# A change to a kernel

A Trainium2 kernel in raw Bass. Each change is traced through the code before it is run; then its result is given, and at the end why.

## The inputs

From the reference program:

~~~python
D_MODEL = 1024
BATCH = 1
SEQ = 512
DEPTH = 2
ROPE_THETA = 10000.0
NORM_EPS = 1e-6
BRANCH_W = D_MODEL // 2
N_BRANCH = 3
GLA_HEADS = 4
GLA_DV = BRANCH_W // GLA_HEADS
GLA_DK = GLA_DV // 2
GLA_RANK = 16
GLA_TAU = 16.0
GLA_CHUNK = 64
GLA_QK_W = GLA_HEADS * GLA_DK
DIFF_HEADS = 4
DIFF_D = BRANCH_W // (2 * DIFF_HEADS)
DIFF_QK_W = DIFF_HEADS * 2 * DIFF_D
DIFF_QBLOCK = 128
DIL_HEADS = 8
DIL_HD = BRANCH_W // DIL_HEADS
DIL_W = DIL_HEADS * DIL_HD
DIL_PATTERNS = ((128, 1), (512, 4), (2048, 16))
DIL_QBLOCK = 64
IN_SPLITS = (
    GLA_QK_W, GLA_QK_W, BRANCH_W, BRANCH_W, GLA_RANK, GLA_RANK,
    DIFF_QK_W, DIFF_QK_W, BRANCH_W, BRANCH_W,
    DIL_W, DIL_W, BRANCH_W, BRANCH_W,
    N_BRANCH * D_MODEL,
)
IN_COLS = sum(IN_SPLITS)
kernel_name = "hybrid_gla_diff_dilated_encoder"
_drawn_inputs = setup_inputs
def setup_inputs(seed: int = 0) -> dict:
    key = jax.random.key(seed)
    ks = jax.random.split(key, 12)
    nrm = jax.random.normal
    return {
        "x": nrm(ks[0], (BATCH, SEQ, D_MODEL), jnp.float32),
        "norm_g": 1.0 + 0.02 * nrm(ks[1], (DEPTH, D_MODEL), jnp.float32),
        "w_in": nrm(ks[2], (DEPTH, D_MODEL, IN_COLS), jnp.float32) * D_MODEL ** -0.5,
        "gla_gate_up": nrm(ks[3], (DEPTH, 2, GLA_RANK, GLA_QK_W), jnp.float32) * GLA_RANK ** -0.5,
        "gla_gate_b": 0.02 * nrm(ks[4], (DEPTH, 2, GLA_QK_W), jnp.float32),
        "gla_norm_g": 1.0 + 0.02 * nrm(ks[5], (DEPTH, GLA_DV), jnp.float32),
        "diff_lambda": 0.1 * nrm(ks[6], (DEPTH, 4, DIFF_D), jnp.float32),
        "diff_norm_g": 1.0 + 0.02 * nrm(ks[7], (DEPTH, 2 * DIFF_D), jnp.float32),
        "w_branch": nrm(ks[8], (DEPTH, N_BRANCH, BRANCH_W, D_MODEL), jnp.float32) * BRANCH_W ** -0.5,
        "w_out": nrm(ks[9], (DEPTH, D_MODEL, D_MODEL), jnp.float32) * D_MODEL ** -0.5,
        "final_norm_g": 1.0 + 0.02 * nrm(ks[10], (D_MODEL,), jnp.float32),
    }
def setup_inputs(seed=0):
    import zlib
    import numpy as np
    out = dict(_drawn_inputs(seed))
    spreads = {}
    factors = {'gla_gate_b': 8.0, 'gla_norm_g': 6.054, 'diff_norm_g': 8.0, 'final_norm_g': 2.918}
    for name, (base, spread) in spreads.items():
        noise = np.random.default_rng([zlib.crc32(name.encode()), seed]).standard_normal(out[name].shape)
        drawn = base * np.exp(spread * noise) if base else spread * noise
        out[name] = __import__('jax').numpy.asarray(drawn.astype(out[name].dtype))
    for name, factor in factors.items():
        out[name] = (out[name] * factor).astype(out[name].dtype)
    return out
~~~

## The kernel

This version passes the check below. Parts that the changes do not touch are left out, as marked.

~~~python
import math
from contextlib import ExitStack
import numpy as np
import concourse.bass as bass
from concourse import mybir
F32 = mybir.dt.float32
F32R = mybir.dt.float32r
U32 = mybir.dt.uint32
ACT = mybir.ActivationFunctionType
ALU = mybir.AluOpType
AX_X = mybir.AxisListType.X
P = 128
DEPTH, S, D = 2, 512, 1024
KT = D // P
# ... lines 15 to 20 left out
HD = 64
THETA, EPS = 10000.0, 1e-6
PATTERNS = ((128, 1), (512, 4), (2048, 16))
TAU = 16.0
TILES = ["v0", "v1", "v2", "v3", "a", "bq", "bk", "cq", "ck", "ag", "bg", "cg", "m0", "m1", "m2", "m3", "m4", "m5"]
NT = len(TILES)
T = {name: n for n, name in enumerate(TILES)}
UNIT_TILES = TILES[4:]
GU = 3 + len(UNIT_TILES)
ROWS_LAYER = 1 + NG * GU + 12 + 8
BRANCH_ROW, OUT_ROW = 1 + NG * GU, 1 + NG * GU + 12
RAW = 3
LOADS_FIRST = [len([n for n in range(4) if (n + 1) % RAW == s]) for s in range(RAW)]
LOADS_GROUP = [len(range(s, GU, RAW)) for s in range(RAW)]
LOADS_LAYER = [LOADS_FIRST[s] + NG * LOADS_GROUP[s] + len([c for c in range(3, 20) if (c + 2) % RAW == s]) for s in range(RAW)]
assert sum(LOADS_LAYER) == ROWS_LAYER
SLOT = [1, 2, 0, 3, 0, 1, 2, 3, 0, 1, 2, 3, 0, 1, 2, 0, 3]
VALUES = ["bv", "cv", "av"]
assert len(SLOT) == GU and (GU - 3) % RAW == 2
# ... lines 40 to 45 stand in the diff
BY_PE = [u for u in range(12) if u not in VIA]
PAIRS = len(VIA) // 2
FILLERS = ["cg", "m0", "m1", "m2", "m3", "m4", "m5"]
BY_DVE = ["ag", "bg", "cg"]
BY_ACT = [n for n in TILES if n not in BY_DVE]
C_GA, C_GD, C_LI, C_DL, NPAR = 0, 1, 2, 4, 260
class Signal:
    def __init__(self, sem, per, credit=0):
        self.sem, self.per, self.credit = sem, per, credit
    def at(self, n, k):
        return self.sem, n * self.per + (self.credit + k)
class Chain:
    def __init__(self, eng, steps, n):
        self.eng, self.steps, self.n, self.k = eng, steps, n, 0
    def did(self, ins):
        ins.then_inc(self.steps.sem, 1)
        self.k += 1
        return self.k
    def need(self, k):
        self.eng.wait_ge(*self.steps.at(self.n, k))
    def last(self):
        self.need(self.k)
    def close(self):
        assert self.k == self.steps.per, (self.k, self.steps.per)
def arrival(n):
    if n < 4:
        return (n + 1) % RAW, 0, n // RAW + 1
    if n < 4 + GU:
        s = (n - 4) % RAW
        return s, LOADS_GROUP[s], LOADS_FIRST[s] + (n - 4) // RAW + 1
# ... lines 76 to 81 stand in the diff
    return 4 if u < 3 else T[UNIT_TILES[u - 3]] + 1
def q_of(n, head):
    return 6 * n + head
def high_of(n, head):
    return 6 * n + 2 + head
def low_of(n, head):
    return 6 * n + 4 + head
def steps_of_weights():
    return sum(2 if u in VIA else 3 for u in range(4)) + sum(1 for u in range(4, 12) if u not in VIA)
def unit_of(j):
    return j // 2 if j < 8 else j - 4
def build(nc, x_d, w_d, par_d, up_d, gain_d, cos_d, sin_d, lmask_d, cmask_d, gmask_d, ident_d, out_d, gate_d, xkeep_d, turned_d):
    with ExitStack() as ctx:
        def sb(name, shape, dt=F32):
            return ctx.enter_context(nc.sbuf_tensor(name, shape, dt))
        def bank(name):
            return ctx.enter_context(nc.psum_tensor(name, [P, S], F32))
        def sig(name, per, credit=0):
            return Signal(ctx.enter_context(nc.semaphore(name)), per, credit)
# ... lines 101 to 115 left out
        mean = sb("mean", [P, P], F32R)
# ... lines 117 to 124 left out
        raw_w = sb("raw_w", [P, RAW, 8, P])
# ... lines 126 to 140 left out
        sq_high, sq_low = yl[:, 8, :], yl[:, 9, :]
        low = sb("low", [P, S], F32R)
        att = sb("att", [P, 2, S])
        state = sb("state", [P, NC, DV])
        yh = sb("yh", [P, 3 * NG, S], F32R)
        six = sb("six", [P, 6, S])
        probs, sneg = six[:, 0:4, :], six[:, 4:6, :]
        gates = six[:, :, :].rearrange("p (n g) s -> p n g s", n=2)
        w = sb("w", [P, 2, S])
        za = w
        gstage = sb("gstage", [P, 2, S])
        cos = sb("cos", [P, S])
        sin = sb("sin", [P, S])
        cmask = sb("cmask", [P, S])
        lmask = sb("lmask", [P, 2 * S - P])
        gmask = sb("gmask", [P, 2, P], U32)
        proj = [bank("proj0"), bank("proj1")]
        score = [bank("score0"), bank("score1")]
# ... lines 159 to 165 stand in the diff
        s_up = sig("s_up", 16)
        loaded = [sig(f"loaded{s}", 16 * LOADS_LAYER[s]) for s in range(RAW)]
        s_init = sig("s_init", 0)
        s_passed = sig("s_passed", 0)
        tile_done = sig("tile_done", LAYER_TILES, LAYER_TILES)
        xsum_done = sig("xsum_done", 1)
        xpart_done = sig("xpart_done", KT)
        rturn_done = sig("rturn_done", 1)
        gate_done = sig("gate_done", 1)
        glaatt_done = sig("glaatt_done", 1)
        kturn_done = sig("kturn_done", 1)
        upd_done = sig("upd_done", 1)
        score_done = sig("score_done", 16)
        turn_done = sig("turn_done", len(BY_PE))
        out_done = sig("out_done", 5)
        act_free = sig("act_free", len(BY_ACT) * NG, 2)
        xsq_done = sig("xsq_done", KT)
        xr_done = sig("xr_done", 1)
# ... lines 184 to 209 left out
        low_ready = sig("low_ready", 1)
        up_rounded = sig("up_rounded", 1)
        up_ready = sig("up_ready", 1)
        ul_ready = sig("ul_ready", KT)
        xacc_done = sig("xacc_done", KT - 2, 2 - KT)
        t_ready = sig("t_ready", KT)
        hl_ready = sig("hl_ready", KT)
        cum_ready = sig("cum_ready", 1)
        a_read = sig("a_read", 1)
        b_rotated = sig("b_rotated", 1)
        b_parts = sig("b_parts", 1)
        att_ready = sig("att_ready", 1)
        state_ready = sig("state_ready", 1)
        max_ready = sig("max_ready", 16)
        w_ready = sig("w_ready", len(BY_PE))
        rs_ready = sig("rs_ready", len(VIA))
        turned_32 = sig("turned_32", len(VIA))
        y_read = sig("y_read", 3, 1)
# ... lines 228 to 233 stand in the diff
        z_read = sig("z_read", 24, 6)
        mixed = sig("mixed", 8, 2)
        dve_mix = sig("dve_mix", 24)
        x_ready = sig("x_ready", 8, 8)
        out_ready = sig("out_ready", 5)
        std_done = sig("std_done", 1)
        inv_done = sig("inv_done", 1)
        spread = sig("spread", 2)
        split_done = sig("split_done", ROWS_LAYER, RAW)
        yh_ab = sig("yh_ab", 2 * NG)
        c_rotated = sig("c_rotated", 1)
        c_parts = sig("c_parts", 1)
        pool_grp = sig("pool_grp", 3)
        out_pool = sig("out_pool", 3)
        pool_high = sig("pool_high", ROWS_LAYER)
        s_blank = sig("s_blank", 0)
        sent = [sig(f"sent{m}", 16) for m in range(PAIRS)]
        back = sig("back", PAIRS * 64)
# ... lines 252 to 265 left out
        halves = [slice(0, S // 2), slice(S // 2, S)]
        last_out, last_mean = [proj[1], score[0]], [mbank, turn[0]]
        last_r, last_r_copied = [turn[1], obank], [score[1], proj[0]]
        def low_rank_raw():
            return raw_w[:, arrival(0)[0], 0:2, :].rearrange("p a c -> p (a c)")
# ... lines 271 to 276 left out
        def rows_of(head):
            return slice(HD * head, HD * head + HD)
# ... lines 279 to 283 left out
            return t.rearrange("p n s -> p (n s)").rearrange("p (c k n j) -> p k c n j", c=4, k=QB, n=2)[:, :, :, n, :]
        def paired(t):
            return t.rearrange("p k s -> p (k s)").rearrange("p (m k e) -> p m k e", m=2, k=QB)
        def pair_buffer(m):
            return group[:, 8:10, :] if m == 1 else w
        def by_token(t, b):
            pair = t[:, 2 * P * (b // 2):2 * P * (b // 2) + 2 * P]
            return pair.rearrange("p (a n j) -> p a n j", a=4, n=2)[:, :, b % 2, :]
        def tokens(t, b):
            return t[:, P * b:P * b + P].rearrange("p (a j) -> p a j", a=4)
        def weights_used(G, u):
            return turned_32.at(G, VIA.index(u) + 1) if u in VIA else w_ready.at(G, BY_PE.index(u) + 1)
        def w_free(G, u):
            if u in VIA:
                m = VIA.index(u) // 2
                return sent[m - 2].at(G, 16) if m >= 2 else turn_done.at(G, len([n for n in BY_PE if n < u]))
            return turn_done.at(G, BY_PE.index(u - 2) + 1)
        def apart(eng):
            eng.sem_inc(s_passed.sem, 1)
# ... lines 303 to 311 stand in the diff
            def send(G, m):
                sp.wait_ge(*turned_32.at(G, 2 * m + 2))
                sp.dma_start(turned_d[m, :, :, :].rearrange("x p j -> p x j"), pair_buffer(m)[:, :, :].rearrange("p n s -> p (n s)").rearrange(
                    "p (x j) -> p x j", j=64)).then_inc(sent[m].sem, 16)
            def bring(G, m):
                u = VIA[2 * m]
                if u == 4:
                    sp.wait_ge(*c_parts.at(G, 1))
                    apart(sp)
                sp.wait_ge(*sent[m].at(G, 16))
                weights = paired(wt1 if u < 8 else wt)
                for c in range(4):
                    sp.dma_start(weights[32 * c:32 * c + 32, u % 4 // 2, :, :].rearrange("i k (a j) -> i (k a) j", j=64),
                                 turned_d[m, QB * c:QB * c + QB, :, :].rearrange("x (a i) j -> i (x a) j", i=32)).then_inc(back.sem, 16)
            for L in range(DEPTH):
                for n in range(RAW if L == 0 else 0, RAW + 1):
                    sp.wait_ge(*split_done.at(L, n + 1 - RAW))
                    if n:
                        unit(L, n, arrival(n)[0])
                    else:
                        sp.dma_start(low_rank_raw(), w_d[L * ROWS_LAYER, :, 0:2 * P]).then_inc(loaded[arrival(0)[0]].sem, 16)
                sp.wait_ge(*y_read.at(L * NG, 0))
                sp.dma_start(par[:, :], par_d[L, :, 0:C_DL]).then_inc(s_par.sem, 16)
                sp.wait_ge(*gstored[0].at(L * NG, 0))
                sp.dma_start(gstage[:, 0, 0:4 * HD], par_d[L, :, C_DL:NPAR]).then_inc(s_par.sem, 16)
                if L:
                    sp.wait_ge(*x_ready.at(L, 0))
                    sp.dma_start(xkeep_d, x[:, :, :]).then_inc(x_kept.sem, 16)
                with sp.Fori(0, NG) as i:
                    sp.wait_ge(*soft_ready.at(L * NG + i, 0))
                    sp.dma_start(up[:, :], up_d[L * NG + i, :, :]).then_inc(s_up.sem, 16)
                    for j in range(GU):
                        last = 4 + j - RAW if j >= RAW else 4 + max(n for n in range(GU) if n % RAW == j) - GU
                        sp.wait_ge(*split_done.at(L, i * GU + (last + 1)))
                        unit(L, i * GU + (4 + j), arrival(4 + j)[0])
# ... lines 347 to 351 left out
                for row in range(BRANCH_ROW + RAW, ROWS_LAYER):
                    sp.wait_ge(*split_done.at(L, row - RAW + 1))
                    unit(L, row, arrival(row)[0])
                    if row == BRANCH_ROW + 8:
                        sp.wait_ge(*tile_done.at(L, BRANCH_TILE + 1))
                        if L:
                            sp.wait_ge(*x_kept.at(0, 16))
                        sp.dma_start(x[:, :, :], xkeep_d if L else x_d).then_inc(x_back.sem, 16)
            for h, cols in enumerate(halves):
                for k, n in ((3, 2), (0, 2), (5, 2), (7, 1), (2, 1)):
                    if k >= 3:
                        sp.wait_ge(*out_ready.at(h, k + n - 3))
                    else:
                        sp.wait_ge(*out_pool.at(h, k + n))
                    sp.dma_start(out_d[:, k:k + n, cols], y[:, k:k + n, cols]).then_inc(s_out.sem, 16)
            sp.wait_ge(*s_out.at(0, 16 * 10))
        @block.gpsimd
        def _(pool):
            pool.sem_inc(split_done.sem, RAW)
            pool.memset(wh[:, OUT_SLOT[0], :, 4 * RANK:P].bitcast(F32), 0.0).then_inc(s_blank.sem, 1)
            pool.wait_ge(*s_blank.at(0, 1))
            def split_high(L, i, n, slot, free):
                s, per_group, count = arrival(n)
                src = raw_w[:, s, :, :]
                pool.wait_ge(*loaded[s].at(L, 16 * (i * per_group + count)))
                pool.wait_ge(*tile_done.at(L, free))
                apart(pool)
                pool.tensor_scalar(wh[:, slot, :, :], src, 1.0, 1.0, ALU.mult, ALU.mult).then_inc(pool_high.sem, 1)
            def split_low(L, i, n, slot):
                src = raw_w[:, arrival(n)[0], :, :]
                pool.wait_ge(*pool_high.at(L, i * GU + (n + 1)))
                apart(pool)
                for k in range(0, KT, KT // 2):
                    half = slice(k, k + KT // 2)
                    ins = pool.tensor_tensor(wl[:, slot, half, :], src[:, half, :], wh[:, slot, half, :].bitcast(F32), ALU.subtract)
                ins.then_inc(split_done.sem, 1)
            def split(L, i, n, slot, free):
                split_high(L, i, n, slot, free)
                split_low(L, i, n, slot)
            for L in range(DEPTH):
                pool.wait_ge(*loaded[arrival(0)[0]].at(L, 16 * arrival(0)[2]))
                pool.wait_ge(*tile_done.at(L, OUT_TILE + 5 - LAYER_TILES))
                apart(pool)
                high_cols, low_cols = slice(0, 2 * RANK), slice(2 * RANK, 4 * RANK)
                low_rank_src = low_rank_raw().rearrange("p (k c) -> p k c", k=KT)
                pool.tensor_scalar(wh[:, OUT_SLOT[0], :, high_cols], low_rank_src, 1.0, 1.0, ALU.mult, ALU.mult).then_inc(pool_high.sem, 1)
                pool.wait_ge(*pool_high.at(L, 1))
                apart(pool)
                pool.tensor_tensor(wh[:, OUT_SLOT[0], :, low_cols], low_rank_src,
                                   wh[:, OUT_SLOT[0], :, high_cols].bitcast(F32), ALU.subtract).then_inc(split_done.sem, 1)
# ... lines 402 to 411 stand in the diff
                split(L, 0, 4, SLOT[3], 1)
                def tiles(i):
                    G = L * NG + i
                    grp = Chain(pool, pool_grp, G)
                    for u in range(4, GU):
                        if u == 3 + UNIT_TILES.index("m1"):
                            pool.wait_ge(*swapped.at(G, 2 * 64))
                            apart(pool)
                            grp.did(pool.tensor_tensor(raw[:, :, :], raw[:, :, :], cos[:, :].unsqueeze(1).to_broadcast([P, 2, S]), ALU.mult))
                            grp.did(pool.tensor_tensor(rot[:, :, :], rot[:, :, :], sin[:, :].unsqueeze(1).to_broadcast([P, 2, S]), ALU.mult))
                            grp.last()
                            apart(pool)
                            pool.tensor_tensor(raw[:, :, :], raw[:, :, :], rot[:, :, :], ALU.add).then_inc(c_rotated.sem, 1)
                        if u == 3 + UNIT_TILES.index("m2"):
                            pool.wait_ge(*qk_high.at(G, 4))
                            pool.wait_ge(*split_done.at(L, i * GU + (u + 1)))
                            apart(pool)
                            grp.did(low_parts(pool, raw, 1, 0))
# ... lines 430 to 448 left out
                        for k in range(2 * NG):
                            pool.tensor_scalar(yh[:, k, :], y[:, k, :], 1.0, 1.0, ALU.mult, ALU.mult).then_inc(yh_ab.sem, 1)
                    last = (NG - 1) * NT + 1 + freed_by(GU - 4 + c) if c < BRANCH_SLOTS else BRANCH_TILE + 2 * (c - BRANCH_SLOTS + 1)
                    split(L, 0, BRANCH_ROW + c, SLOT[c % BRANCH_SLOTS], last)
                for o in range(8):
                    last = BRANCH_TILE if o == 0 else BRANCH_TILE + 2 * (9 + o) if o < SPLIT else OUT_TILE + o - SPLIT + 1
                    split(L, 0, OUT_ROW + o, OUT_SLOT[o % SPLIT], last)
            for h, cols in enumerate(halves):
                for k in range(3):
                    pool.wait_ge(*rx_ready.at(DEPTH + h, 1))
                    pool.wait_ge(*xg_done.at(0, k + 1))
                    apart(pool)
                    pool.tensor_tensor(y[:, k, cols], x[:, k, cols], rx[:, cols], ALU.mult).then_inc(out_pool.sem, 1)
        @block.scalar
        def _(act):
            act.sem_inc(act_free.sem, 2)
            act.sem_inc(wt_ready.sem, 1)
            act.sem_inc(soft_ready.sem, 1)
# ... lines 467 to 475 stand in the diff
                act.wait_ge(*x_ready.at(n - 1, e + 1))
                act.activation(uh(e), x[:, e, :], ACT.Copy, scale=gain_of(n, e)).then_inc(uh_ready.sem, 1)
# ... lines 478 to 493 stand in the diff
                high_unscaled(0, e)
            for dst, src in ((cmask[:, :], cmask_d), (cos[:, :], cos_d), (sin[:, :], sin_d), (gmask[:, :, :], gmask_d),
                             (ident[:, :], ident_d), (lmask[:, :], lmask_d)):
                act.dma_start(dst, src).then_inc(s_const.sem, 16)
            for L in range(DEPTH):
                rsqrt_of_x(L)
                def high_scaled(*tiles):
                    for k in tiles:
                        act.wait_ge(*t_ready.at(L, k + 1))
                        act.activation(hh[:, k, :], tbanks[k % 3][:, :], ACT.Copy).then_inc(hh_ready.sem, 1)
                early = (0, 1, 2, 3, 4, 5) if L else (0, 1, 2, 3)
                high_scaled(*early)
                def load_gates(d):
                    for s in range(2):
                        act.wait_ge(*gstored[s].at((L + 1) * NG, 0))
                    act.dma_start(gates[:, d % 2, :, :], gate_d[3 * d:3 * d + 3, :, :].rearrange(
                        "g p s -> p g s")).then_inc(gloaded[d % 2].sem, 16)
                def group(i, first):
# ... lines 512 to 554 left out
                    def gla_rows():
                        have("a")
                        up_rows, low_rows = slice(0, DK), slice(DK, P)
                        for m, src in enumerate((up_rows, low_rows)):
# ... lines 559 to 641 left out
                    for u in range(4):
                        exp(2 * u + 2)
                        exp(2 * u + 3)
                        if u == 0:
                            high_parts(1)
                            act.wait_ge(*out_done.at(G, 1))
                            act.activation(mbank[:, :], obank[:, :], ACT.Square).then_inc(sq_done.sem, 1)
# ... lines 649 to 671 left out
                    grp.did(act.activation(rr[:, 0, :], mbank[:, :], ACT.Ln, bias=cst[:, 0:1]))
# ... lines 673 to 699 left out
                for e in range(KT if L + 1 < DEPTH else KT - 1):
# ... lines 701 to 703 left out
                    elif e < 3:
                        act.wait_ge(*xsq_done.at(DEPTH, e + 1))
                        act.activation(x[:, e, :], x[:, e, :], ACT.Copy, scale=gain_of(DEPTH, e)).then_inc(xg_done.sem, 1)
            act.wait_ge(*xacc_done.at(DEPTH, KT - 6))
            for h, cols in enumerate(halves):
                act.wait_ge(*x_ready.at(DEPTH - 1, KT + h))
                act.activation(six[:, sq_slot(KT - 1), cols], x[:, KT - 1, cols], ACT.Square).then_inc(xsq_done.sem, 1)
                act.wait_ge(*xsum_done.at(DEPTH - 1 + h, 1))
# ... lines 712 to 715 left out
        def _(dve):
            dve.sem_inc(y_read.sem, 1)
            dve.sem_inc(z_read.sem, 6)
            dve.sem_inc(x_ready.sem, 8)
            dve.sem_inc(mixed.sem, 2)
            for t, val in ((att[:, 0, 0:P], 1 / P), (cst[:, 0:1], EPS), (cst[:, 1:2], 1.0),
                           (state[:, :, :], 0.0)):
                last = dve.memset(t, val)
            last.then_inc(s_init.sem, 1)
            dve.wait_ge(*s_init.at(0, 1))
            dve.tensor_copy(mean[:, :], att[:, 0, 0:P]).then_inc(s_mean.sem, 1)
            dve.wait_ge(*s_mean.at(0, 1))
            dve.memset(att[:, :, :], 0.0).then_inc(s_mean.sem, 1)
            dve.wait_ge(*s_mean.at(0, 2))
            def add_square(n, e):
                dve.wait_ge(*xsq_done.at(n, e + 1))
                if e >= 2:
                    dve.wait_ge(*xacc_done.at(n, e - 1))
                dve.tensor_tensor(six[:, 0, :], six[:, 0, :], six[:, sq_slot(e), :], ALU.add).then_inc(xacc_done.sem, 1)
# ... lines 735 to 742 stand in the diff
                              ALU.subtract).then_inc(first_low.sem, 1)
            def normed(n, k, dst):
                return dve.scalar_tensor_tensor(dst, x[:, k, :], gain_of(n, k), mbank[:, :], ALU.mult, ALU.mult)
            for L in range(DEPTH):
                chain = Chain(dve, dve_pre, L)
                dve.wait_ge(*xr_done.at(L, 1))
                def low_part(k):
                    dve.wait_ge(*hh_ready.at(L, k + 1))
                    dve.tensor_tensor(hl[:, k, :], tbanks[k % 3][:, :], hh[:, k, :].bitcast(F32), ALU.subtract).then_inc(hl_ready.sem, 1)
                def low_rank_parts():
                    dve.wait_ge(*tile_done.at(L, 1))
                    dve.wait_ge(*rx_ready.at(L, 1))
                    rows, more = slice(0, 4 * RANK), slice(4 * RANK, 8 * RANK)
                    dve.tensor_tensor(turn[1][rows, :], turn[1][rows, :], rx[rows, :], ALU.mult).then_inc(low_scaled.sem, 1)
                    dve.wait_ge(*low_scaled.at(L, 1))
                    dve.tensor_copy(low[rows, :], turn[1][rows, :]).then_inc(low_rounded.sem, 1)
                    dve.wait_ge(*low_rounded.at(L, 1))
                    dve.tensor_tensor(low[more, :], turn[1][rows, :], low[rows, :].bitcast(F32), ALU.subtract).then_inc(low_ready.sem, 1)
# ... lines 761 to 773 left out
                def lambda_sums():
# ... lines 775 to 777 left out
                    chain.did(dve.tensor_tensor_reduce(junk[:, :], dl[:, 0, :], dl[:, 1, :], 1.0, 0.0, ALU.mult, ALU.add, sc[:, 0:1]))
                    chain.last()
                    apart(dve)
                    chain.did(dve.tensor_tensor_reduce(junk[:, :], dl[:, 2, :], dl[:, 3, :], 1.0, 0.0, ALU.mult, ALU.add, sc[:, 1:2]))
# ... lines 782 to 791 left out
                def group(i, first):
# ... lines 793 to 802 left out
                    dve.tensor_scalar(rest, turn[0][:, :], up[:, P:P + 1], 0.0, ALU.add, ALU.min).then_inc(min_done.sem, 1)
# ... lines 804 to 806 left out
                    f, b = slice(0, DK), slice(DK, P)
                    grp.did(dve.tensor_tensor_scan(cum[f, :], cmask[f, :], rest[f, :], 0.0, ALU.mult, ALU.add))
                    grp.did(dve.tensor_tensor_scan(cum[b, ::-1], cmask[b, ::-1], rest[b, ::-1], 0.0, ALU.mult, ALU.add))
# ... lines 810 to 829 left out
                    dve.tensor_tensor(w[:, :, :], raw_b[:, :, :], rot_b[:, :, :], ALU.add).then_inc(b_rotated.sem, 1)
# ... lines 831 to 834 left out
                    def silu(k, name):
                        dve.wait_ge(*tanh_done.at(G, k + 1))
                        free(dve.scalar_tensor_tensor(sg[:, k, :], sg[:, k, :], 1.0, proj[T[name] % 2][:, :], ALU.add, ALU.mult))
# ... lines 838 to 846 left out
                    dve.tensor_tensor(attsum[:, :], att[:, 0, :], att[:, 1, :], ALU.add).then_inc(att_ready.sem, 1)
                    def row_max(j):
# ... lines 849 to 851 left out
                        else:
# ... lines 853 to 856 left out
                            dve.tensor_tensor_reduce(sneg[:, j % 2, :], score[j % 2][:, :], lmask[:, S - P - P * b:2 * S - P - P * b], -1.0, 3.0e38,
                                                     ALU.add, ALU.min, negmax[:, j:j + 1]).then_inc(max_ready.sem, 1)
# ... lines 859 to 862 left out
                    f, b = slice(0, DK), slice(DK, P)
                    def update(n):
                        return (mbank if n % 2 else turn[1])[:, (n // 2) * DV:(n // 2 + 1) * DV]
                    for n in range(NC - 1):
# ... lines 867 to 869 left out
                        dve.scalar_tensor_tensor(state[f, n + 1, :], state[f, n, :], decay[f, n:n + 1], update(n)[f, :], ALU.mult, ALU.add)
                        ins = dve.scalar_tensor_tensor(state[b, r - 1, :], state[b, r, :], decay[b, r:r + 1], update(r)[b, :], ALU.mult, ALU.add)
# ... lines 872 to 874 left out
                    def weights(u):
                        if u < 4:
# ... lines 877 to 885 left out
                            dve.scalar_tensor_tensor(w[:, u % 2, :], probs[:, c % 4, :], rs[:, c:c + 1], w[:, u % 2, :],
                                                     ALU.mult, ALU.add).then_inc(w_ready.sem, 1)
# ... lines 888 to 904 left out
                    def turn_32(u):
                        j = 2 * u if u < 4 else u + 4
                        dve.wait_ge(*scaled.at(G, VIA.index(u) + 1))
                        if u < 4:
                            dve.wait_ge(*rs_ready.at(G, VIA.index(u) + 1))
                            grp.did(dve.scalar_tensor_tensor(probs[:, j % 4, :], probs[:, (j + 1) % 4, :], rs[:, j + 1:j + 2], probs[:, j % 4, :],
                                                             ALU.mult, ALU.add))
# ... lines 912 to 919 left out
                    for u in range(1, 4):
                        weights(u)
                        if u == 1:
                            dve.wait_ge(*sq_done.at(G, 1))
                            dve.wait_ge(*sq_high_done.at(G, 1))
                            dve.tensor_tensor(sq_low, mbank[:, :], sq_high.bitcast(F32), ALU.subtract).then_inc(sq_low_done.sem, 1)
# ... lines 926 to 958 left out
                    for b in range(QB):
                        dve.scalar_tensor_tensor(tokens(y[h0, 2 * NG + i, :], b), by_token(mbank[h0, :], b), 0.5, tokens(sg[h0, 2, :], b), ALU.mult, ALU.mult)
                    dve.scalar_tensor_tensor(y[h1, 2 * NG + i, :], mbank[h1, :], 0.5, sg[h1, 2, :], ALU.mult, ALU.mult).then_inc(y_read.sem, 1)
# ... lines 962 to 970 left out
                for d in range(KT):
                    dve.wait_ge(*gloaded[d % 2].at(L, 16 * (d // 2 + 1)))
                    for g in range(3):
# ... lines 974 to 980 left out
                        dve.scalar_tensor_tensor(dst, gates[:, d % 2, g, :], 1.0, zbanks[zt % 6][:, :], ALU.add, ALU.mult).then_inc(z_read.sem, 1)
                        if g == 1:
                            dve.wait_ge(*z_read.at(L, zt + 1))
                            mix.did(dve.tensor_tensor(za[:, 0, :], za[:, 0, :], za[:, 1, :], ALU.add))
                    dve.wait_ge(*z_read.at(L, 3 * d + 3))
                    mix.did(dve.tensor_tensor(hh[:, d, :], za[:, 0, :], za[:, 1, :], ALU.add))
                    mix.did(dve.tensor_tensor(za[:, 0, :], za[:, 0, :], za[:, 1, :], ALU.add))
# ... lines 988 to 991 left out
                for e in range(KT if L + 1 < DEPTH else KT - 1):
                    dve.wait_ge(*tile_done.at(L, OUT_TILE + e + 1))
                    dve.scalar_tensor_tensor(x[:, e, :], proj[e % 2][:, :], 0.5, x[:, e, :], ALU.mult, ALU.add).then_inc(x_ready.sem, 1)
# ... lines 995 to 1001 left out
            def last_update(h):
                dve.wait_ge(*tile_done.at(DEPTH - 1, OUT_TILE + KT + h))
                dve.scalar_tensor_tensor(x[:, KT - 1, halves[h]], last_out[h][:, halves[h]], 0.5, x[:, KT - 1, halves[h]],
                                         ALU.mult, ALU.add).then_inc(x_ready.sem, 1)
# ... lines 1006 to 1012 left out
                    dve.scalar_tensor_tensor(y[:, k, halves[h]], x[:, k, halves[h]], gain_of(DEPTH, k), last_r[h][:, halves[h]],
                                             ALU.mult, ALU.mult).then_inc(out_ready.sem, 1)
            last_update(0)
            last_inverse(0)
            last_normed(0, 3, 4)
            last_update(1)
            last_normed(0, 5, 6, 7)
            last_inverse(1)
            last_normed(1, 3, 4, 5, 6, 7)
        @block.tensor
        def _(pe):
            pe.sem_inc(tile_done.sem, LAYER_TILES)
            pe.wait_ge(*s_mean.at(0, 1))
            zeros = state[:, :, :].rearrange("p n d -> p (n d)")
            for cols in (S, S):
                pe.matmul(mbank[:, 0:cols], mean[:, :].bitcast(F32), zeros[:, 0:cols], start=True, stop=True)
            def x_mean_rest(n):
                pe.wait_ge(*xacc_done.at(n, KT - 2))
                pe.matmul(mbank[:, :], mean[:, :].bitcast(F32), six[:, sq_slot(0), :], start=True, stop=False)
# ... lines 1032 to 1042 stand in the diff
                        last = pe.matmul(dst, a[:, slot, k, :], b[:, k, :], start=(k == 0 and a is wh and b is hh),
                                         stop=(k == KT - 1 and a is wl))
                return last
            for L in range(DEPTH):
                def low_rank(ks):
                    for k in ks:
                        pe.wait_ge(*uh_ready.at(L, k + 1))
                        pe.matmul(turn[1][:, :], wh[:, OUT_SLOT[0], k, :], uh(k), start=(k == 0), stop=False)
                        pe.wait_ge(*ul_ready.at(L, k + 1))
                        last = pe.matmul(turn[1][:, :], wh[:, OUT_SLOT[0], k, :], ul(k), start=False, stop=(k == KT - 1))
                    return last
                def first_values():
                    def part(b, k, x_part, w_part, start, stop):
                        return pe.matmul(proj[b][:, 0:3 * P], x_part[:, P * b:P * b + P], w_part[:, 0:3, k, :], start=start, stop=stop)
                    pe.wait_ge(*act_free.at(L, 0))
                    pe.wait_ge(*pool_high.at(L, 4))
                    for b in range(2):
                        for k in range(KT):
                            pe.wait_ge(*uh_ready.at(L, k + 1))
                            part(b, k, uh(k), wh, k == 0, False)
                    for b in range(2):
                        for k in range(KT):
                            pe.wait_ge(*ul_ready.at(L, k + 1))
                            part(b, k, ul(k), wh, False, False)
                    if L:
                        low_rank(range(4, KT)).then_inc(tile_done.sem, 1)
                    pe.wait_ge(*s_const.at(1, 0))
                    pe.wait_ge(*rx_ready.at(L, 1))
                    apart(pe)
                    for q in range(QB):
                        last = pe.transpose(turn[0][:, P * q:P * q + P], rx[:, P * q:P * q + P], ident[:, :])
                    last.then_inc(rturn_done.sem, 1)
                    pe.wait_ge(*split_done.at(L, 4))
                    for b in range(2):
                        for k in range(KT):
                            last = part(b, k, uh(k), wl, False, k == KT - 1)
                        last.then_inc(tile_done.sem, 1)
                if L == 0:
# ... lines 1081 to 1089 stand in the diff
                    low_rank(range(4))
                    x_mean_last(L)
                first_values()
                def group(i, first):
                    G = L * NG + i
                    def arrived(u):
                        pe.wait_ge(*split_done.at(L, i * GU + (u + 2)))
                    def bank_free(t):
                        if t >= 2:
                            pe.wait_ge(*free_of(TILES[t - 2], L, i))
                        else:
                            pe.wait_ge(*act_free.at(L, len(BY_ACT) * i + (t - 1)))
                    def project(name, ks=range(KT)):
                        t, u = T[name], 3 + UNIT_TILES.index(name)
                        if 0 in ks:
                            arrived(u)
                            bank_free(t)
                        last = product(proj[t % 2][:, :], SLOT[u], ks)
                        if KT - 1 in ks:
# ... lines 1109 to 1127 left out
                    for b in range(2 if first else 0, QB):
                        bank_free(b)
                        for k in range(KT):
                            for n, (a, c) in enumerate(((x_high, wh), (x_high, wl), (x_low, wh))):
# ... lines 1132 to 1148 left out
                    for b in range(QB):
                        t = slice(P * b, P * b + P)
                        for n in range(2):
                            r = slice(DK * n, DK * n + DK)
# ... lines 1153 to 1159 left out
                    for n in range(NC):
                        r = slice(CH * (n % 2), CH * (n % 2) + CH)
                        dst = (mbank if n % 2 else turn[1])[:, (n // 2) * DV:(n // 2 + 1) * DV]
# ... lines 1163 to 1165 left out
                    def scores(p):
# ... lines 1167 to 1176 left out
                        for half in range(2):
                            head, b = (half, p) if n == 0 else ((p - 4) // 2, 2 * (p % 2) + half)
                            q = slice(P * b, P * b + P)
# ... lines 1180 to 1195 left out
                    def mean_of(dst, n):
                        pe.wait_ge(*sq_low_done.at(G, n))
                        pe.matmul(dst[:, :], mean[:, :], sq_high, start=True, stop=False)
                        pe.matmul(dst[:, :], mean[:, :], sq_low, start=False, stop=True).then_inc(out_done.sem, 1)
# ... lines 1200 to 1204 left out
                    for b in range(QB):
                        t = slice(P * b, P * b + P)
                        pe.matmul(obank[:, t], v[:, b, 0:DV], attsum[:, t], start=(b == 0), stop=False, skip_group_check=True)
                        for n in (2 * b, 2 * b + 1):
                            t = slice(CH * n, CH * n + CH)
# ... lines 1210 to 1212 left out
                    for u in range(1, 4):
                        scores(u + 1)
                        fill(5)
                        if u == 1:
                            mean_of(mbank, 1)
# ... lines 1218 to 1220 left out
                    values((obank[:, :], slice(P, 2 * P), [wt[:, k, :] for k in range(QB)]))
# ... lines 1222 to 1241 left out
                    values((mbank[0:HD, :].rearrange("p (m e) -> p m e", m=2), slice(2 * P, 2 * P + HD), [paired(wt1)[:, :, k, :] for k in range(QB)]),
                           (mbank[HD:P, :].rearrange("p (m e) -> p m e", m=2), slice(2 * P + HD, 3 * P), [paired(wt)[:, :, k, :] for k in range(QB)]))
# ... lines 1244 to 1246 left out
                with pe.Fori(0, 2) as half:
# ... lines 1248 to 1260 left out
                    for together in ((0, 1), (2,), (3,), (4,), (5,)):
                        for is_low in range(2):
                            for n in together:
                                if not is_low:
                                    pe.wait_ge(*split_done.at(L, half * 6 + (BRANCH_ROW + n + 1)))
                                branch_products(n, is_low)
                pe.wait_ge(*act_free.at(L + 1, 0))
                for e in range(2):
                    pe.wait_ge(*split_done.at(L, OUT_ROW + e + 1))
                    for k in range(KT - 1):
                        if e == 0:
                            pe.wait_ge(*mixed.at(L, k + 1))
                        product(proj[e][:, :], OUT_SLOT[e % SPLIT], [k])
                pe.wait_ge(*mixed.at(L, KT))
                for e in range(KT if L + 1 < DEPTH else KT - 1):
                    if e >= 2:
                        pe.wait_ge(*split_done.at(L, OUT_ROW + e + 1))
                        pe.wait_ge(*x_ready.at(L, e - 1))
                    product(proj[e % 2][:, :], OUT_SLOT[e % SPLIT], range(KT) if e >= 2 else [KT - 1]).then_inc(tile_done.sem, 1)
            def last_product(h, ks):
                for k in ks:
                    for a, b in ((wh, hh), (wh, hl), (wl, hh)):
                        last = pe.matmul(last_out[h][:, halves[h]], a[:, OUT_SLOT[(KT - 1) % SPLIT], k, :], b[:, k, halves[h]],
                                         start=(k == 0 and a is wh and b is hh), stop=(k == KT - 1 and a is wl))
                return last
            def last_square_sum(h, slot, first):
                for n in range(2):
                    t = slice(P * (2 * h + n), P * (2 * h + n) + P)
                    last = pe.matmul(last_mean[h][:, n:n + 1], six[:, slot, t], mean[:, 0:1].bitcast(F32), start=first and n == 0, stop=not first and n == 1,
                                     skip_group_check=True)
                return last
            def last_spread(h):
                pe.wait_ge(*inv_done.at(h, 1))
                for dst in (last_r[h], last_r_copied[h]):
                    for n in range(2):
                        t = slice(P * (2 * h + n), P * (2 * h + n) + P)
# ... lines 1297 to 1299 left out
            pe.wait_ge(*split_done.at(DEPTH - 1, OUT_ROW + KT))
# ... lines 1301 to 1303 left out
            pe.wait_ge(*xacc_done.at(DEPTH, KT - 2))
            for h in range(2):
                last_square_sum(h, sq_slot(0), True)
            last_product(1, range(KT // 4, KT // 2))
            pe.wait_ge(*xsq_done.at(DEPTH, KT))
            last_square_sum(0, sq_slot(KT - 1), False).then_inc(xsum_done.sem, 1)
# ... lines 1310 to 1312 left out
            pe.wait_ge(*xsq_done.at(DEPTH, KT + 1))
            last_square_sum(1, sq_slot(KT - 1), False).then_inc(xsum_done.sem, 1)
# ... lines 1315 to 1342 left out
def stream(w_in, w_branch, w_out):
    at = columns()
# ... lines 1345 to 1358 left out
    for i in range(NG):
        for u, cols in enumerate(order[GU * i:GU * i + GU]):
# ... lines 1361 to 1411 left out
~~~

## The check

Each version is built for the chip and then run in the instruction-level simulator with its race detector on. The run must end, and the outputs must be finite and agree with the reference within bounds. A version can fail by a data race, a semaphore race, a deadlock, NaN or inf, wrong values, a read of memory that it has not written, or a refusal by the build. The simulator fills memory that was never written with NaN and refuses most reads of bytes that still belong to an earlier tile.

## Change 1, to the kernel above

~~~diff
--- before.py
+++ after.py
@@ -40,6 +40,7 @@
 SPLIT = 4
 OUT_SLOT = [3, 1, 2, 0]
 BRANCH_SLOTS = 3
+X_PARTS = [slice(0, 1), slice(1, 2), slice(2, 4), slice(4, 6), slice(6, 8)]
 LAYER_TILES = 1 + NG * NT + 24 + 8
 BRANCH_TILE, OUT_TILE = 1 + NG * NT, 1 + NG * NT + 24
 VIA = list(range(4,8))
@@ -76,6 +77,8 @@
     c = n - BRANCH_ROW
     s = (c + 2) % RAW
     return s, 0, LOADS_FIRST[s] + NG * LOADS_GROUP[s] + c // RAW
+def part_of_x(e):
+    return next(n for n, t in enumerate(X_PARTS) if t.start <= e < t.stop)
 def sq_slot(e):
     return 0 if e == 0 else 1 + (e - 1) % 5
 def freed_by(u):
@@ -159,7 +162,7 @@
         turn = [bank("turn0"), bank("turn1")]
         obank, mbank = bank("obank"), bank("mbank")
         zbanks = score + turn + [obank, mbank]
-        s_x = [sig(f"s_x{n}", 16) for n in range(4)]
+        s_x = [sig(f"s_x{n}", 16) for n in range(len(X_PARTS))]
         s_const = sig("s_const", 16 * 6)
         s_gain = sig("s_gain", 16)
         s_par = sig("s_par", 32)
@@ -228,6 +231,7 @@
         sq_low_done = sig("sq_low_done", 2)
         s_mean = sig("s_mean", 0)
         first_low = sig("first_low", 0)
+        pair_added = sig("pair_added", 0)
         dve_grp = sig("dve_grp", 15 + steps_of_weights())
         ab_normed = sig("ab_normed", 1)
         yl_ready = sig("yl_ready", 3 * NG)
@@ -303,9 +307,11 @@
         @block.sync
         def _(sp):
             sp.dma_start(low_rank_raw(), w_d[0, :, 0:2 * P]).then_inc(loaded[arrival(0)[0]].sem, 16)
-            for n in range(4):
-                t = slice(2 * n, 2 * n + 2)
+            for n, t in enumerate(X_PARTS):
                 sp.dma_start(x[:, t, :], x_d[:, t, :]).then_inc(s_x[n].sem, 16)
+            for n in range(1, RAW):
+                slot = arrival(n)[0]
+                sp.dma_start(raw_w[:, slot, :, :], w_d[n, :, :].rearrange("p (t c) -> p t c", c=P)).then_inc(loaded[slot].sem, 16)
             def unit(L, row, slot):
                 sp.dma_start(raw_w[:, slot, :, :], w_d[L * ROWS_LAYER + row, :, :].rearrange(
                     "p (t c) -> p t c", c=P)).then_inc(loaded[slot].sem, 16)
@@ -402,10 +408,10 @@
                 if L == 0:
                     for n in range(1, 4):
                         split_high(L, 0, n, OUT_SLOT[n], OUT_TILE + 5 + n - LAYER_TILES)
+                    for n in range(2, 4):
+                        split_low(L, 0, n, OUT_SLOT[n])
                     pool.wait_ge(*first_low.at(0, 1))
                     pool.sem_inc(split_done.sem, 1)
-                    for n in range(2, 4):
-                        split_low(L, 0, n, OUT_SLOT[n])
                 else:
                     for n in range(1, 4):
                         split(L, 0, n, OUT_SLOT[n], OUT_TILE + 5 + n - LAYER_TILES)
@@ -467,9 +473,6 @@
             for s in range(2):
                 act.sem_inc(gstored[s].sem, 16)
             act.dma_start(gain[:, :], gain_d).then_inc(s_gain.sem, 16)
-            for n in range(1, RAW):
-                slot = arrival(n)[0]
-                act.dma_start(raw_w[:, slot, :, :], w_d[n, :, :].rearrange("p (t c) -> p t c", c=P)).then_inc(loaded[slot].sem, 16)
             act.wait_ge(*s_init.at(0, 1))
             act.activation(rs[:, 0:2], cst[:, 0:2], ACT.Square)
             def high_unscaled(n, e):
@@ -478,16 +481,16 @@
             def square_of_x(n, e):
                 act.wait_ge(*x_ready.at(n - 1, e + 1))
                 if e >= 6:
-                    act.wait_ge(*(xacc_done.at(n, e - 5) if n else xpart_done.at(0, e - 4)))
+                    act.wait_ge(*(xacc_done.at(n, e - 5) if n else pair_added.at(0, 1) if e == 6 else xpart_done.at(0, 2)))
                 act.activation(six[:, sq_slot(e), :], x[:, e, :], ACT.Square).then_inc(xsq_done.sem, 1)
             def rsqrt_of_x(n):
-                act.wait_ge(*(xsum_done.at(n - 1, 1) if n else xpart_done.at(0, KT)))
+                act.wait_ge(*(xsum_done.at(n - 1, 1) if n else xpart_done.at(0, 5)))
                 act.activation(rx, mbank[:, :], ACT.Ln, bias=cst[:, 0:1], scale=P / D).then_inc(act_pre.sem, 1)
                 act.wait_ge(*act_pre.at(n, 1))
                 act.activation(mbank[:, :], rx, ACT.Exp, scale=-0.5).then_inc(xr_done.sem, 1)
                 act.activation(rx, rx, ACT.Exp, scale=-0.5).then_inc(rx_ready.sem, 1)
             for e in range(KT):
-                act.wait_ge(*s_x[e // 2].at(0, 16))
+                act.wait_ge(*s_x[part_of_x(e)].at(0, 16))
                 if e == 0:
                     act.wait_ge(*s_gain.at(0, 16))
                 square_of_x(0, e)
@@ -735,8 +738,14 @@
             def low_unscaled(n, e):
                 dve.wait_ge(*uh_ready.at(n, e + 1))
                 dve.scalar_tensor_tensor(ul(e), x[:, e, :], gain_of(n, e), uh(e).bitcast(F32), ALU.mult, ALU.subtract).then_inc(ul_ready.sem, 1)
+            def add_pair(m):
+                dve.wait_ge(*xsq_done.at(0, 2 * m + 2))
+                a, b = sq_slot(2 * m), sq_slot(2 * m + 1)
+                dve.tensor_tensor(six[:, a, :], six[:, a, :], six[:, b, :], ALU.add).then_inc(pair_added.sem, 1)
             for e in range(KT):
                 low_unscaled(0, e)
+                if e in (1, 3, 5):
+                    add_pair(e // 2)
             dve.wait_ge(*pool_high.at(0, 2))
             apart(dve)
             dve.tensor_tensor(wl[:, OUT_SLOT[1], :, :], raw_w[:, arrival(1)[0], :, :], wh[:, OUT_SLOT[1], :, :].bitcast(F32),
@@ -1032,11 +1041,10 @@
             def x_mean_last(n):
                 pe.wait_ge(*xsq_done.at(n, KT))
                 pe.matmul(mbank[:, :], mean[:, :].bitcast(F32), six[:, sq_slot(KT - 1), :], start=False, stop=True).then_inc(xsum_done.sem, 1)
-            def x_mean_part(k):
-                pe.wait_ge(*xsq_done.at(0, k + 1))
-                last = pe.matmul(mbank[:, :], mean[:, :].bitcast(F32), six[:, sq_slot(k), :], start=(k == 0), stop=(k == KT - 1))
-                last.then_inc(xpart_done.sem, 1)
-                return last
+            def x_mean_part(m):
+                pe.wait_ge(*(pair_added.at(0, m + 1) if m < 3 else xsq_done.at(0, m + 4)))
+                pe.matmul(mbank[:, :], mean[:, :].bitcast(F32), six[:, sq_slot(2 * m if m < 3 else m + 3), :],
+                          start=(m == 0), stop=(m == 4)).then_inc(xpart_done.sem, 1)
             def product(dst, slot, ks):
                 for k in ks:
                     for a, b in ((wh, hh), (wh, hl), (wl, hh)):
@@ -1081,9 +1089,11 @@
                     pe.wait_ge(*s_blank.at(0, 1))
                     pe.wait_ge(*split_done.at(0, 1))
                     for k in range(KT):
-                        x_mean_part(k)
+                        if k in (3, 5, 6, 7):
+                            x_mean_part((k - 3) // 2 if k < 6 else k - 4)
                         last = low_rank([k])
                     last.then_inc(tile_done.sem, 1)
+                    x_mean_part(4)
                 else:
                     x_mean_rest(L)
                     pe.wait_ge(*split_done.at(L, 1))
~~~

### Trace

1. The hunks in order.
 - Constants: `X_PARTS`, five slices covering x tiles 0, 1, 2-3, 4-5, 6-7.
 - `part_of_x(e)`: index of the slice that holds tile e.
 - `s_x`: five semaphores instead of four.
 - `pair_added`: a new semaphore with per 0.
 - SP: five x loads, and the first raw loads for rows 1 and 2 into `raw_w`.
 - Pool: for layer 0, `split_low` of rows 2 and 3 comes before the `first_low` wait and the bare `sem_inc` of `split_done`.
 - ACT: the two raw loads go; the `square_of_x`, `rsqrt_of_x` and `s_x` waits are re-aimed.
 - DVE: `add_pair` adds pairs of squares in `six`.
 - PE: `x_mean_part(m)` has five parts, with new call places; it uses `mbank` and `xpart_done`.

2. x loads. `part_of_x` for e = 0..7 gives 0, 1, 2, 2, 3, 3, 4, 4. The slices are disjoint and together cover 0..8. Each DMA increments its own semaphore by 16, and ACT waits `s_x[part_of_x(e)].at(0, 16)` = 16, the full count. The Trainium skill, in its DMA page, says that only the full 16 means all data has landed, and that holds here. DVE reads x tile e only after `uh_ready` e+1, which follows ACT's wait. Closed.

3. Raw loads on SP. `arrival(1)` is slot 2 and `arrival(2)` is slot 0; the low-rank load is in slot 1. These are first writes of the slots, each increments its own `loaded[slot]`, and the counts equal those of the ACT version. The next load into slot 1 (row 3) still waits `split_done.at(0, 1)` = 0 + 3 + 1 = 4. The removed ACT block carried no wait. `n` is rebound later without harm, and `unit` takes its own parameters. Closed.

4. Slots of `six`. `sq_slot` for e = 0..7 is 0, 1, 2, 3, 4, 5, 1, 2. `add_pair(0)` waits xsq 2 and puts slot 0 + slot 1 into slot 0. `add_pair(1)` waits xsq 4 and puts 2 + 3 into 2. `add_pair(2)` waits xsq 6 and puts 4 + 5 into 4. Every input was written by ACT before its increment. The three adds share no slot, so DVE has no same-engine read-after-write between them. Both inputs and the output are fp32 SBUF at the same partitions, legal on VectorE.

5. Can a reused slot be overwritten too early? Square 6 writes slot 1, last read by `add_pair(0)`; ACT waits `pair_added.at(0, 1)` = 1, which is that add. Square 7 writes slot 2, written by `add_pair(1)` and read by PE part 1. ACT waits `xpart_done.at(0, 2)`, and part 1 itself waited pair 2. Both accesses are covered. Slot 3's read by `add_pair(1)` is ordered before xpart 2 as well. Closed by the conditional wait in `square_of_x`.

6. PE parts. The loop calls at k = 3, 5, 6, 7: m = (3-3)//2 = 0, (5-3)//2 = 1, 6-4 = 2, 7-4 = 3; then `x_mean_part(4)` after the loop. Parts 0..2 wait pair 1, 2, 3 and read slots 0, 2, 4. Part 3 waits `xsq_done` 7 and reads `sq_slot(6)` = 1. Part 4 waits 8 and reads `sq_slot(7)` = 2. All eight squares are summed exactly once. `start` is only on m = 0 and `stop` on m = 4; the low-rank group runs in `turn[1]`, another bank, so `first_mm` in `mbank` does not disturb it.

7. Consumer: `rsqrt_of_x(0)` waits `xpart_done.at(0, 5)` = 5, reached exactly by part 4. The semaphore's per of 8 no longer equals the count, but every printed use has n = 0, so the mismatch moves no threshold. `last` is now the value of `low_rank([k])`, which returns its matmul; `last.then_inc(tile_done.sem, 1)` remains valid. Part 4 comes after it on `mbank` only.

8. Is there a cycle? Part 0 at k = 3 follows `low_rank` 0..2, needing uh and ul up to 3. DVE gives pair 1 right after `low_unscaled(1)`, needing uh 2 and xsq 2. ACT's e = 6 needs only pair 1. ACT's e = 7 needs xpart 2: PE reaches part 1 after `low_rank` 0..4, needing ul 5, and pair 2, which follows ul 4. Both need only ACT tiles up to 4. PE's part 2 needs pair 3, after tile 5, and part 3 needs square 6. Then `low_rank([7])` needs uh 8, and square 7 has been released by part 1. PE also waits `split_done` 4 from Pool's low-rank split, which depends only on DMA and the initial increments. No cycle.

9. Pool reorder. `split_done` starts at 3 and the low-rank split makes it 4. Then come `split_low(2)`, `split_low(3)` and the bare increment after `first_low`. Previously value 5 meant row 1; now 5 normally means row 2 and 6 means row 3. SP's group loads: j = 0 has last = 4 + 15 - 17 = 2, waits 3 + 3 = 6 and overwrites slot 0 (row 2). j = 1 has last = 3, waits 7 and overwrites slot 1 (row 3). j = 2 has last = 1, waits 5 and overwrites slot 2 (row 1). Can j = 2's 5 pass before DVE's first low read of slot 2? SP has already passed 7 at j = 1, and 7 includes the bare increment behind `first_low`. Closed by issue order of SP's waits.

10. Can the bare increment overtake the split completions? Pool's `pool.wait_ge(*first_low.at(0, 1))` does not wait for `split_low(3)`. The PSUM page of the Trainium skill distinguishes sequencer increments from engine completion, so overtaking is conceivable. In the old order `first_low` depended on `pool_high` 2, so the low-rank increment was behind it; now that cover is missing for rows 2 and 3. Test the waits: value 6 needs two of the three increments. The pair without `split_low(2)` would be row 3 plus the bare one, but row 3 is later on Pool than row 2, in each core's own sequence. So 6 always includes row 2, which is what j = 0 needs. Value 7 needs all three. Data is safe either way; the remaining question is whether a strict detector objects that 6 may be met by either row 3 or the bare increment.

11. PE's use: `first_values` reads `wl` after `split_done.at(L, 4)` = 7, needing all three increments. `arrived(3)` starts at 8, beyond them. `split_low(2)` waits pool_high 3 and `split_low(3)` waits 4, both already issued by the preceding `split_high` calls. Moving them before `first_low` makes no dependency, since DVE's low waits only `pool_high` 2 and its own tiles. Layer 1 keeps the old order.

12. Weighing. The riskiest new data access is square 7 into slot 2, closed by `xpart_done.at(0, 2)`. The renumbered `split_done` values are saved by SP reaching 7 before j = 2. No data fault or cycle is found. The one residue is the unwaited bare increment beside `split_low(3)` on one semaphore, possible grounds for a semaphore race. The forecast is a pass, with that as the main doubt.

Verdict before the run: it passes the check (chance of passing: 70 in 100).

### Result

The version failed with a semaphore race.

~~~text
SemaphoreRace: SP (I-8786) waits for semaphore $188 split_done >= 6, which can be met by Pool (I-565) (incremented it to 5), Pool (I-569) (incremented it to 6) and also by Pool (I-565) (incremented it to 5), Pool (I-571) (incremented it to 7): on hardware the wait may pass after either.
~~~

## Trying a fix

Step 10 found this fault: in the message, I-565 is the low split of row 2, I-569 that of row 3 and I-571 the bare `sem_inc`. SP's `split_done` >= 6 has two meeting pairs. Row 3's increment must land before the bare one is issued.

~~~diff
--- before.py
+++ after.py
@@ -411,4 +411,5 @@
                     for n in range(2, 4):
                         split_low(L, 0, n, OUT_SLOT[n])
+                    pool.wait_ge(*split_done.at(0, 3))
                     pool.wait_ge(*first_low.at(0, 1))
                     pool.sem_inc(split_done.sem, 1)
~~~

`split_done.at(0, 3)` is 3 + 3 = 6: the initial 3, the low-rank split, row 2 and row 3. All come earlier on Pool, so the wait can end, and the bare increment can only make 7. SP's 6 is then met in one way. The counts do not move, and `first_low` does not depend on this wait. The remaining risk is a fault elsewhere in the new square sums that this race hid; the trace leaves little room for one. Chance of passing: 88 in 100.

The patched version passed the check.

The pass bears out the cause and shows no second fault; the patched version was not run on a chip. The patch cures the fault: Pool really waits until row 3's increment has landed. It keeps the change's order of the lows. It gives up Pool's freedom to run past that wait before `split_low(3)` has completed. Moving the bare increment back before the lows would also serve, but would take back that hunk.

## Why change 1 failed

The rule is that an increment which a wait for at least a count does not include, and which could stand in for one that it does include, must be ordered after that wait or after the increments it does include. The bare increment was ordered after neither for SP's wait for 6. The rule is the race detector's, as the message applies it.

Before the change, the bare increment was issued before both lows, and they followed it in Pool order.

On a chip (not run), the early pass seems harmless. That wait guards slot 0, row 2, and I-565 is in both sets. The Trainium skill's GPSIMD page has each core finish its share before its next instruction, and completion needs all eight. The waits for 7 need all three increments.

The trace in hindsight. Step 10 reached the very ambiguity, asking whether a detector objects that "6 may be met by either row 3 or the bare increment" and rightly noting that 6 always includes row 2. It then wrote "Data is safe either way" and left the detector as a question. Step 12 called this "possible grounds for a semaphore race" and still forecast a pass.

The untested assumption was that safe data makes an ambiguous wait acceptable. The check lists a semaphore race as its own failure, so the question left open in step 10 was the one that decided the verdict.

The counts of steps 5, 7 and 9 hold, and the patched version passed with no other fault shown.

To carry over. When a bare `sem_inc` is moved behind engine instructions that increment the same semaphore, look at each wait whose count does not include the bare one. If the bare increment could stand in for one that the wait counts, it must be ordered after that wait, or after the increments that the wait counts, for example by a wait on their completion. Otherwise the threshold can be met by different increments, and this check fails even where the data are safe.
